# A change to a kernel

A Trainium2 kernel in raw Bass. Each change is traced through the code before it is run; then its result is given, and at the end why.

## The inputs

From the reference program:

~~~python
D_MODEL = 1024
BATCH = 1
SEQ = 256
DEPTH = 2
DEC_BATCH = 8
DEC_SEQ = 1
PAST_LEN = 256
PAGE_SIZE = 128
S5_WIDTH = D_MODEL // 4
S5_GROUP = 16
S5_GROUPS = S5_WIDTH // S5_GROUP
S5_STATE = 64
SB_HEADS = 4
SB_HEAD_DIM = 64
SB_WIDTH = SB_HEADS * SB_HEAD_DIM
SB_BLOCK = 128
SB_BIAS_INIT = -7.0
RET_WIDTH = D_MODEL - S5_WIDTH - SB_WIDTH
RET_HEADS = 4
RET_DV = RET_WIDTH // RET_HEADS
RET_DK = RET_DV // 2
RET_QK = RET_HEADS * RET_DK
RET_CHUNK = 128
ROPE_BASE = 10000.0
D_FF = 2816
CONV_W = 3
LN_EPS = 1e-5
RMS_EPS = 1e-6
ALPHA = (2.0 * DEPTH) ** 0.25
BETA = (8.0 * DEPTH) ** -0.25
SPLITS = [S5_WIDTH, SB_WIDTH, SB_WIDTH, SB_WIDTH, RET_QK, RET_QK, RET_WIDTH, RET_WIDTH]
D_IN = sum(SPLITS)
kernel_name = "hybrid_s5_stickbreak_retention_convffn_step"
F32 = jnp.float32
~~~

The reference program's inputs, by name, type and shape:

~~~text
x_prompt: float32 [1, 256, 1024]
x_sample: float32 [8, 1, 1024]
cache_k: float32 [2, 20, 128, 4, 64]
cache_v: float32 [2, 20, 128, 4, 64]
state_s5_re: float32 [2, 8, 16, 64]
state_s5_im: float32 [2, 8, 16, 64]
state_ret: float32 [2, 8, 4, 64, 128]
state_conv: float32 [2, 8, 2, 5632]
page_table: int32 [8, 2]
ln_in_g: float32 [1024]
ln_in_b: float32 [1024]
w_in: float32 [2, 1024, 2560]
s5_lambda_re: float32 [2, 16, 64]
s5_lambda_im: float32 [2, 16, 64]
s5_log_step: float32 [2, 16]
s5_b_re: float32 [2, 16, 64, 16]
s5_b_im: float32 [2, 16, 64, 16]
s5_c_re: float32 [2, 16, 16, 64]
s5_c_im: float32 [2, 16, 16, 64]
s5_d: float32 [2, 256]
s5_w_glu: float32 [2, 256, 256]
norm_a_g: float32 [2, 256]
norm_b_g: float32 [2, 256]
sb_logit_bias: float32 [2, 4]
ret_gn_g: float32 [2, 512]
ret_gn_b: float32 [2, 512]
w_out: float32 [2, 1024, 1024]
ln1_g: float32 [2, 1024]
ln1_b: float32 [2, 1024]
ffn_w_up: float32 [2, 1024, 5632]
ffn_conv_w: float32 [2, 3, 5632]
ffn_conv_b: float32 [2, 5632]
ffn_w_down: float32 [2, 2816, 1024]
ln2_g: float32 [2, 1024]
ln2_b: float32 [2, 1024]
~~~

## The kernel

This version passes the check below. Parts that the changes do not touch are left out, as marked.

~~~python
import math
from contextlib import ExitStack
import numpy as np
import concourse.bass as bass
from concourse import mybir
F32 = mybir.dt.float32
F32R = mybir.dt.float32r
ALU = mybir.AluOpType
ACT = mybir.ActivationFunctionType
P = 128
SEQ, NS = 256, 8
T = SEQ + NS
DEPTH, D_MODEL, D_FF = 2, 1024, 2816
KT = D_MODEL // P
FT = D_FF // P
HEADS, DH, DV = 4, 64, 128
PAGES, PAGE, POOL = 2, 128, 20
ALPHA = (2.0 * DEPTH) ** 0.25
# ... lines 19 to 22 left out
U, QB_, KB, VB_, QC, KC, VC, GC = 0, 2, 4, 6, 8, 10, 12, 16
N_IN, N_OUT, N_UP = 20, KT, 2 * FT
N_DOWN = KT * FT // 8
UNITS = N_IN + N_OUT + N_UP + N_DOWN
RING = 5
RAW, RAW_UP = 3, 2
RAWS = [RAW, RAW_UP, RAW, RAW_UP]
GB = T + 2
UP = N_IN + N_OUT
SPLIT = [i for i in range(N_IN, UNITS) if not UP <= i < UP + RAW_UP]
SPLITS = len(SPLIT)
# ... lines 34 to 50 stand in the diff
for _n, _w in PER.items():
    COL[_n] = _at
    _at += _w
PER_LAYER = _at - 2 * KT
N_VEC = 2 * KT + DEPTH * PER_LAYER
CONSTS = ["mean_v", "mean_d", "ident", "tri", "ones", "mask", "mean_w"]
# ... lines 57 to 64 left out
def hybrid_step(nc, A, O):
    with ExitStack() as ctx:
        sems = {}
        def S(name):
            if name not in sems:
                sems[name] = ctx.enter_context(nc.semaphore(name))
            return sems[name]
# ... lines 72 to 81 left out
        hb = at("hb", [P, N_IN, T])
# ... lines 83 to 90 left out
        VBC = at("VBC", [P, NS, DV])
# ... lines 92 to 104 left out
        ring = at("ring", [P, RING, 8, P])
# ... lines 106 to 135 left out
        sq2 = at("sq2", [P, 2, T])
        sg = sq2
        rs2 = at("rs2", [P, T])
        lnr = at("lnr", [P, T])
        sqt = at("sqt", [P, 3, T])
        acc = at("acc", [P, 2, T])
        rms2 = at("rms2", [P, 2, T], over=("sqt", 0))
        ysb = at("ysb", [P, 2, 256], over=("sqt", 0))
        sqa = at("sqa", [P, 2, T], over=("acc", 0))
# ... lines 145 to 161 left out
        gcol = at("gcol", [P, RAW, 2])
# ... lines 163 to 166 left out
        ps = ctx.enter_context(nc.psum_tensor("ps", [P, 8, 512], F32))
        def pv(L, name, i=0, n=1):
            c = L * PER_LAYER + COL[name] + i
            return vec[:, c:c + n]
        PER_LN = {"lnc": 1, "lnd": KT, "lnsq": KT, "lnmean": 1, "lnvar": 1, "lnmu2": 1,
                  "lnv": 1, "lnln": 1, "lnr": 1, "xn": KT, "zg": KT, "nmr": 1}
        def needq(eng, name, q, k):
            eng.wait_ge(S(name), q * PER_LN[name] + k)
# ... lines 175 to 179 left out
            def did(self, ins, name=None):
                name = name or self.own
                ins.then_inc(S(name), 1)
                self.n[name] = self.n.get(name, 0) + 1
                self.last = (name, self.n[name])
            def settle(self):
                if self.last:
                    self.eng.wait_ge(S(self.last[0]), self.last[1])
        def need(eng, name, L, k):
            eng.wait_ge(S(name), L * PERL[name] + k)
        def in_bank(i):
            return i if i < RAW else (i + 1) % 2
        PERL = {"in_evac": N_IN - RAW, "x": KT, "xo": KT // 2, "turns1": HJ, "lnacc1": 3,
                "lnacc2": 2,  "z": 16, "cf": 1, "s5st": 1, "tph": 2, "tab": 4, "cneg": 1, "bu": 4, "buev": 4,
                "s5rd": 2, "s5x": 2, "s5y": 2, "yd": 2, "gelu": 1,
                "glu": 2, "sig": 1, "ya": 1, "sqa": 1, "rms": 2, "rmsl": 1, "rmsr": 1, "cata": 2,
                "qk": 1, "trk": 1, "kd": 1, "trv": 2, "vt": 2, "trvb": 1, "vbt": 1,
                "vb": 2, "vbev": 2, "rin": 4, "ri": 4, "rstate": 1, "rso": 1, "srg": 1, "sr": 1, "qs": 5,
                "rsq": 1, "otev": 1, "rot": 1, "osamp": 1, "ro": 4, "oev": 4, "gmean": 4, "gd": 4, "gsq": 4,
                "gvar": 4, "gv1": 1, "gr": 1, "gsil": 2,
# ... lines 200 to 206 left out
        def by_pool(i):
            return i in (N_IN, N_IN + 1) or (i >= UP + N_UP and i % 2 == 0)
# ... lines 209 to 214 left out
        def ring_slot(n):
            return n % RING
        def sample_rows(bank, cols):
            return ps[:, bank, 0:cols].rearrange("p (k r) -> p k r", r=32)
        block = ctx.enter_context(nc.Block())
        @block.sync
# ... lines 221 to 226 stand in the diff
                    need(sp, "s5y", L - 1, 2)
                    need(sp, "cf", L - 1, 1)
                    need(sp, "glu", L - 1, 2)
                    need(sp, "bu", L - 1, 4)
                    sp.wait_ge(S("dve_x0"), L * 2)
                    sp.dma_start(s5in[:], A["s5in"][L]).then_inc(S("ld_s5in"), 16)
                    sp.dma_start(s5b[:], A["s5b"][L]).then_inc(S("ld_s5b"), 16)
                sp.dma_start(s5c[:], A["s5c"][L]).then_inc(S("ld_s5c"), 16)
                sp.dma_start(s5x0[:], A["s5x0"][L]).then_inc(S("ld_x0"), 16)
                sp.dma_start(wglu[:], A["wglu"][L]).then_inc(S("ld_wglu"), 16)
            def unit(L, i):
                n = L * UNITS + i
                if n >= RING:
                    former = n - RING
                    if former % UNITS in SPLIT:
# ... lines 242 to 248 stand in the diff
                    idx = sp.value_load(pidx[0:1, s:s + 1], min_val=0, max_val=POOL - 1)
                    src = A[what][L][bass.ds(idx, 1)].rearrange("a p c -> p (a c)")
                    sp.dma_start(kv[:, s // PAGES, s % PAGES], src).then_inc(S("ld_kv"), 16)
            for L in range(DEPTH):
                for i in range(4):
                    unit(L, i)
                    if L == 0 and i == 0:
                        sp.dma_start(s5b[:], A["s5b"][0]).then_inc(S("ld_s5b"), 16)
                        sp.dma_start(vec[:, 2 * KT:], A["vec"][:, 2 * KT:]).then_inc(S("ld_vec"), 16)
                if L == 0:
                    layer_params(0)
                    sp.dma_start(pidx[:], A["pages"]).then_inc(S("ld_pages"), 16)
                    sp.dma_start(cst[:, 2:], A["cst"][:, 2:]).then_inc(S("ld_cst"), 16)
                    sp.dma_start(rope[:], A["rope"]).then_inc(S("ld_tabs"), 16)
                    sp.dma_start(dtab[:], A["dtab"]).then_inc(S("ld_tabs"), 16)
                    sp.dma_start(kdec[:], A["kdec"]).then_inc(S("ld_tabs"), 16)
                    sp.dma_start(gam[:], A["gam"]).then_inc(S("ld_tabs"), 16)
                    sp.wait_ge(S("ld_pages"), 16)
                else:
                    sp.wait_ge(S("used"), UNITS * L)
                    need(sp, "spre", L - 1, 1)
                    sp.wait_ge(S("st_prev"), 16 * L)
                for i in range(4, 13):
# ... lines 272 to 274 left out
                    if i == 8:
                        sp.dma_start(SR[:], A["sret"][L]).then_inc(S("ld_sr"), 16)
                sp.dma_start(prev[:], A["prev"][L]).then_inc(S("ld_prev"), 16)
                need(sp, "sbzs", L, 1)
                for i in range(13, UNITS):
                    unit(L, i)
                    if i < 17:
# ... lines 282 to 291 stand in the diff
            mm = nc.tensor.matmul
            holder = {}
            def claim(bank, reader, L, k):
                if bank in holder:
                    h = holder[bank]
                    (needr if h[0] == "rawh" else needq if h[0] in PER_LN else need)(pe, *h)
                holder[bank] = (reader, L, k)
                return ps[:, bank]
            def unit_ready(n):
                pe.wait_ge(S(f"ld_w{ring_slot(n)}"), 16 * (n // RING + 1))
            def tile8(L, i, out, rhs, ready=None):
                n = L * UNITS + i
                unit_ready(n)
                for k in range(8):
                    if ready:
                        ready(k)
                    ins = mm(out, ring[:, ring_slot(n), k], rhs(k), start=(k == 0), stop=(k == 7))
                E.did(ins, "used")
            def split_product(out, i, b, hi, lo, start, stop):
                wh, wl = w_hi[:, split_slot(i), b], w_lo[:, split_slot(i), b]
                mm(out, wh, hi, start=start, stop=False)
                mm(out, wh, lo, start=False, stop=False)
                return mm(out, wl, hi, start=False, stop=stop)
            def ln_shift(q):
                bank = claim(4, "lnd", q, KT)
                E.did(mm(bank[:, 0:T], C["mean_v"], z[:, 0], start=True, stop=True), "lnc")
            def sum_banks(q):
                if q < 2 * DEPTH:
                    return claim(5, "rawh", q, 1), claim(6, "lnv", q, 1)
                return claim(5, "xn", q, KT), claim(6, "lnv", q, 1)
            def ln_most(q, b1, b2):
                need(pe, "lnacc1", 0, q + 1)
                mm(b1[:, 0:T], C["mean_d"], acc[:, 0], start=True, stop=False)
                need(pe, "lnacc2", 0, q)
                mm(b2[:, 0:T], C["mean_d"], acc[:, 1], start=True, stop=False)
            def ln_last(q, b1, b2):
                needq(pe, "lnd", q, KT)
                E.did(mm(b1[:, 0:T], C["mean_d"], z[:, KT - 1], start=False, stop=True), "lnmean")
                needq(pe, "lnsq", q, KT)
                E.did(mm(b2[:, 0:T], C["mean_d"], sqt[:, (KT - 1) % 3], start=False, stop=True), "lnvar")
# ... lines 332 to 335 left out
            def raw_unit(q, i):
                return q // 2 * UNITS + (UP if q % 2 else 0) + i
            def raw_tile(q, i, k, out):
                ins = mm(out[:, 0:GB], ring[:, ring_slot(raw_unit(q, i)), k], zgs[q % 2][:, k], start=(k == 0),
                         stop=(k == KT - 1))
                if k == KT - 1:
# ... lines 342 to 351 stand in the diff
                            need(pe, "lnacc1", 0, 1)
                            mm(b1[:, 0:T], C["mean_d"], acc[:, 0], start=True, stop=False)
                        if t == KT - 1:
                            E.did(mm(b1[:, 0:T], C["mean_d"], z[:, t], start=False, stop=True), "lnmean")
                        needq(pe, "lnsq", q, t + 1)
                        E.did(mm(b2[:, 0:T], C["mean_d"], sqt[:, t % 3], start=(t == 0), stop=(t == KT - 1)),
                              "lnvar" if t == KT - 1 else "lnsq_pe")
                else:
                    for k in range(KT):
# ... lines 361 to 364 left out
                        needq(pe, "zg", q, k + 1)
                        raw_tile(q, 0, k, out)
            def raw_next(q, i):
                out = claim(i, "rawh", q, i + 1)
                unit_ready(raw_unit(q, i))
                for k in range(KT):
                    raw_tile(q, i, k, out)
            def s5_b(L, hf, c):
                pe.wait_ge(S("ld_s5b"), 16 * (L + 1))
                needr(pe, "rawh", 2 * L, hf + 1)
                for jj in range(HJ):
                    bank = claim(4 + jj, "buev", L, 2 * hf + c + 1)
                    ins = mm(bank[:, 0:T], s5b[32 * jj:32 * jj + 32, c, hf * P:(hf + 1) * P],
                             hb[32 * jj:32 * jj + 32, U + hf], start=True, stop=True)
                E.did(ins, "bu")
            def s5_c(L, hf):
# ... lines 381 to 384 left out
                bank = claim(2, "yd", L, hf + 1)
                for c, X in enumerate((P1, P3)):
                    for jj in range(HJ):
                        mm(bank[32 * jj:32 * jj + 32, 0:SEQ], cf[:, c, hf * HJ + jj], X[:, jj, 0:SEQ],
                           start=(c == 0), stop=(c == 1), tile_position=(0, 32 * jj))
                for c in range(2):
                    for jj in range(HJ):
                        j = hf * HJ + jj
                        ins = mm(bank[32 * jj:32 * jj + 32, SEQ:T], s5c[:, c, j], s5o[:, c, j, 1:NS + 1],
                                 start=(c == 0), stop=(c == 1), tile_position=(0, 32 * jj))
                E.did(ins, "s5y")
            def s5_glu(L):
                need(pe, "gelu", L, 1)
                pe.wait_ge(S("ld_wglu"), 16 * (L + 1))
                for m in range(2):
                    bank = claim(2 + m, "sig", L, 1)
                    for k in range(2):
                        ins = mm(bank[:, 0:T], wglu[:, k, m * P:(m + 1) * P], yg[:, k],
                                 start=(k == 0), stop=(k == 1))
                    E.did(ins, "glu")
            def rms(L, sq, wait, reader, name, b):
                need(pe, wait, L, 1)
                bank = claim(b, reader, L, 1)
                for k in range(2):
                    ins = mm(bank[:, 0:T], C["mean_w"], sq[:, k], start=(k == 0), stop=(k == 1))
                E.did(ins, name)
            def transposes(L):
                need(pe, "in_evac", L, VC + 4 - RAW)
                for tt in range(2):
                    bank = claim(4 + tt, "vt", L, tt + 1)
                    for h in range(HEADS):
                        ins = nc.tensor.transpose(bank[:, h * P:(h + 1) * P],
                                                  hb[:, VC + h, tt * P:(tt + 1) * P], C["ident"])
# ... lines 418 to 424 stand in the diff
                            ins = mm(bank[32 * h:32 * h + 32, b * DV:(b + 1) * DV], v, C["ident"], start=True, stop=True,
                                     tile_position=(0, 32 * h))
                    E.did(ins, "vb")
            def k_transposes(L):
                need(pe, "qk", L, 1)
                bank = claim(2, "kd", L, 1)
                for tt in range(2):
                    for half in range(2):
                        ins = nc.tensor.transpose(bank[:, tt * 256 + half * P:tt * 256 + (half + 1) * P],
                                                  hb[:, KC + half, tt * P:(tt + 1) * P], C["ident"])
                E.did(ins, "trk")
            def causal(bank, h, k0, q0):
                r = slice(64 * (h % 2), 64 * (h % 2) + 64)
                kk, qq = hb[r, k0 + h // 2], hb[r, q0 + h // 2]
                mm(bank[:, 0:SEQ], kk[:, 0:P], qq[:, 0:SEQ], start=True, stop=True)
                return mm(bank[:, SEQ:DEC], kk[:, P:SEQ], qq[:, P:SEQ], start=True, stop=True)
            def ret_inner(L):
                need(pe, "qk", L, 1)
                banks = [claim(4 + h, "ri", L, h + 1) for h in range(HEADS)]
                for k0, q0, o0, o1 in ((0, 0, 0, SEQ), (P, P, SEQ, DEC)):
                    for half in range(2):
                        for h in range(HEADS):
                            r = slice(32 * h, 32 * h + 32)
                            ins = mm(banks[h][:, o0:o1], hb[r, KC + half, k0:k0 + P], hb[r, QC + half, q0:SEQ],
                                     start=(half == 0), stop=(half == 1))
                            if k0 and half:
                                E.did(ins, "rin")
            def ret_state(L):
                need(pe, "kd", L, 1)
                need(pe, "vt", L, 2)
                bank = claim(3, "rso", L, 1)
                for h in range(HEADS):
                    o = bank[64 * (h % 2):64 * (h % 2) + 64, (h // 2) * DV:(h // 2 + 1) * DV]
                    for tt in range(2):
                        ins = mm(o, KD[:, tt, 64 * h:64 * h + 64], VT[:, tt, h * DV:(h + 1) * DV],
                                 start=(tt == 0), stop=(tt == 1))
                E.did(ins, "rstate")
            def ret_samples(L):
                need(pe, "srg", L, 1)
                need(pe, "qs", L, 5)
                bank = claim(2, "osamp", L, 1)
                for half in range(2):
                    mm(bank[:, 256:288], C["ones"], qkd[:, half].rearrange("p b h -> p (b h)"),
                       start=(half == 0), stop=(half == 1))
                for bl in range(2):
                    for half in range(2):
                        for g in range(4):
                            ins = mm(bank[32 * g:32 * g + HEADS, bl * DV:(bl + 1) * DV], qsd[:, half, 2 * g + bl],
                                     SR[:, 2 * g + bl, half], start=(half == 0), stop=(half == 1),
                                     tile_position=(0, 32 * g))
                E.did(ins, "rsq")
            def ret_samples_turn(L):
                need(pe, "otev", L, 1)
                bank = claim(6, "osamp", L, 1)
# ... lines 479 to 481 left out
            def ret_out(L):
                need(pe, "vt", L, 2)
                for h in range(HEADS):
                    need(pe, "ri", L, h + 1)
                    bank = claim(OUT_BANK[h], "oev", L, h + 1)
                    mm(bank[:, 0:SEQ], VT[:, 0, h * DV:(h + 1) * DV], RI[:, h, 0:SEQ], start=True, stop=False)
                    E.did(mm(bank[:, P:SEQ], VT[:, 1, h * DV:(h + 1) * DV], RI[:, h, SEQ:DEC], start=False, stop=True),
                          "ro")
            def gn_means(L):
                need(pe, "osamp", L, 1)
                for h in range(HEADS):
                    need(pe, "oev", L, h + 1)
                    bank = claim(4 + h, "gd", L, h + 1)
                    E.did(mm(bank[:, 0:T], C["mean_v"], Oh[:, h], start=True, stop=True), "gmean")
            def gn_vars(L):
                for h in range(HEADS):
                    need(pe, "gsq", L, h + 1)
                    bank = claim(4 + h, "gv1", L, 1)
                    E.did(mm(bank[:, 0:T], C["mean_v"], sqo[:, h], start=True, stop=True), "gvar")
            def vb_transposes(L):
                need(pe, "in_evac", L, VB_ + 2 - RAW)
                bank = claim(3, "vbt", L, 1)
                for tt in range(2):
                    for ht in range(2):
                        ins = nc.tensor.transpose(bank[:, tt * 256 + ht * P:tt * 256 + (ht + 1) * P],
                                                  hb[:, VB_ + ht, tt * P:(tt + 1) * P], C["ident"])
# ... lines 508 to 515 stand in the diff
                need(pe, "qb", L, 2)
                pe.wait_ge(S("ld_kv"), 16 * NS * PAGES * (2 * L + 1))
                bank = claim(2, "zrow", L, 1)
                for bl in range(2):
                    for ht in range(2):
                        for g in range(4):
                            k = 2 * bl + ht
                            ins = mm(bank[32 * g:32 * g + 32, 0:2 * P].rearrange("p (a c) -> p a c", a=2),
# ... lines 524 to 526 left out
            def sb_sample_turn(L):
                need(pe, "zrow", L, 1)
                bank = claim(3, "zs", L, 1)
# ... lines 530 to 532 left out
            def sb_tails(L):
                need(pe, "spl", L, 1)
                for h in range(HEADS):
                    bank = claim(4 + h, "zsub", L, h + 1)
                    s0, s1 = SPL[:, h * DEC:h * DEC + SEQ], SPL[:, h * DEC + SEQ:(h + 1) * DEC]
                    mm(bank[:, 0:SEQ], C["tri"], s0, start=True, stop=False)
                    mm(bank[:, P:SEQ], C["ones"], s1, start=False, stop=True)
                    E.did(mm(bank[:, SEQ:DEC], C["tri"], s1, start=True, stop=True), "sbs")
                bank = claim(3, "zsubs", L, 1)
                s0, s1 = SPL[:, 4 * DEC:4 * DEC + 32], SPL[:, 4 * DEC + 32:4 * DEC + 64]
                mm(bank[:, 0:32], C["tri"], s0, start=True, stop=False)
                mm(bank[:, 0:32], C["ones"], s1, start=False, stop=True)
                E.did(mm(bank[:, 32:64], C["tri"], s1, start=True, stop=True), "sbss")
            def sb_values(L):
                need(pe, "w", L, 1)
                need(pe, "vbt", L, 1)
                for ht in range(2):
                    bank = claim(6 + ht, "ybev", L, ht + 1)
                    for h in (2 * ht, 2 * ht + 1):
# ... lines 552 to 554 left out
                        mm(o[:, 0:SEQ], VBt[:, 0, 64 * h:64 * h + 64], w0, start=True, stop=False,
                           tile_position=(0, r))
                        ins = mm(o[:, P:SEQ], VBt[:, 1, 64 * h:64 * h + 64], w1, start=False, stop=True,
                                 tile_position=(0, r))
                    E.did(ins, "sby")
            def sb_sample_values(L):
                need(pe, "w", L, 1)
                pe.wait_ge(S("ld_kv"), 16 * NS * PAGES * (2 * L + 2))
                bank = claim(3, "ysev", L, 1)
                for bl in range(2):
                    for pg in range(PAGES):
                        for g in range(4):
                            b = 2 * g + bl
                            wc = 4 * DEC + 32 * pg + 4 * b
                            ins = mm(bank[32 * g:32 * g + HEADS, 256 * bl:256 * bl + 256], Z[:, wc:wc + HEADS],
                                     kv[:, b, pg], start=(pg == 0), stop=(pg == 1), tile_position=(0, 32 * g))
                E.did(ins, "sbys")
            def sb_values_turn(L):
                need(pe, "ysev", L, 1)
                bank = claim(3, "ybs", L, 1)
                for bl in range(2):
                    for ht in range(2):
# ... lines 577 to 585 stand in the diff
                for i in range(1, RAW):
                    raw_next(2 * L, i)
                    if i == at_["b00"]:
                        s5_b(L, 0, 0)
                for i in range(RAW, N_IN):
                    out = claim(in_bank(i), "in_evac", L, i - RAW + 1)[:, 0:T]
                    tile8(L, i, out, lambda k: x[:, k],
                          (lambda k: need(pe, "x", L, k + 1)) if i == RAW else None)
# ... lines 594 to 597 left out
                    if i == at_["ss"]:
                        sb_sample_scores(L)
                    if i == at_["sc"]:
# ... lines 601 to 604 left out
                    if i == at_["c0"]:
                        s5_c(L, 0)
                    if i == at_["vbt"]:
                        vb_transposes(L)
                    if i == at_["tails"]:
                        sb_tails(L)
                    if i == at_["c1"]:
                        s5_c(L, 1)
                    if i == at_["glu"]:
                        s5_glu(L)
                    if L == 0 and i == at_["vt"]:
                        transposes(L)
                    if i == at_["inner"]:
# ... lines 618 to 623 stand in the diff
                        sb_sample_values(L)
                    if i == at_["rsq"]:
                        ret_samples(L)
                    if i == at_["rt"]:
                        ret_samples_turn(L)
                    if i == at_["yt"]:
                        sb_values_turn(L)
                    if L > 0 and i == at_["vt"]:
# ... lines 632 to 638 stand in the diff
                    if i == at_["rms"]:
                        rms(L, sqa, "sqa", "rmsl", "rms", 2)
                        rms(L, sq2, "sqb", "rmsl", "rms", 3)
                    if i == at_["gvar"]:
                        gn_vars(L)
                ret_state(L)
                outs = [claim(OUT_AT[i], "z", L, i + 1)[:, 0:T] for i in range(3)]
                for k in range(KT):
                    for i in range(3):
                        if k == 0:
                            wait_low(pe, L, N_IN + i)
                        need(pe, "cat_lo_dve" if k > 3 else "cat_lo_pool", L, k % 4 + 1)
                        ins = split_product(outs[i], N_IN + i, k, cat_hi[:, k], cat_lo[:, k], k == 0, k == KT - 1)
                        if k == KT - 1:
                            E.did(ins, "used")
                for i in range(3, N_OUT):
                    out = claim(OUT_AT[i % 4], "z", L, i + 1)[:, 0:T]
                    wait_low(pe, L, N_IN + i)
                    for k in range(KT):
                        ins = split_product(out, N_IN + i, k, cat_hi[:, k], cat_lo[:, k], k == 0, k == KT - 1)
# ... lines 659 to 665 left out
                for i in range(RAW_UP, N_UP):
                    out, u = claim(i % 4, "up_free", L, i + 1)[:, 0:T], UP + i
# ... lines 668 to 673 left out
                for m in range(KT):
                    out = claim(m % 4, "z", L, 8 + m + 1)[:, 0:T]
# ... lines 676 to 690 left out
            ln_sums(2 * DEPTH)
# ... lines 692 to 702 left out
        def bcast(ap, shape, axis):
            return ap.unsqueeze(axis).to_broadcast(shape)
        @block.scalar
        def _(act):
            E = Engine(act, "act_step")
            f = nc.scalar.activation
            def split_hi(L, i):
                n = L * UNITS + i
                act.wait_ge(S(f"ld_w{ring_slot(n)}"), 16 * (n // RING + 1))
                if SPLIT.index(i) < SRING:
                    need(act, "sbys", L, 1)
                else:
                    former = SPLIT[SPLIT.index(i) - SRING]
                    act.wait_ge(S("used"), L * UNITS + former + 1)
                E.did(nc.scalar.copy(w_hi[:, split_slot(i)], ring[:, ring_slot(n)]), "w_hi")
            def logs():
                nc.scalar.preload_act_table_set("natural_log_exp_and_others")
            def square(q, t):
# ... lines 721 to 724 left out
                E.did(f(sqt[:, t % 3], z[:, t], ACT.Square), "lnsq")
# ... lines 726 to 772 left out
            def ln_up(L):
# ... lines 774 to 777 left out
                needq(act, "xn", q - 1, KT)
                act.wait_ge(S("st_kv"), 16 * (L + 1))
                def between(t):
                    if t == 2:
                        split_hi(L, N_IN + 7)
                    if t in (4, 5):
                        split_hi(L, UP + RAW_UP + t - 4)
                ln_scaled(q, gb, between)
                act.wait_ge(S("st_sr"), 16 * (L + 1))
                def upper(t):
# ... lines 788 to 791 left out
                    E.did(nc.scalar.copy(x_hi[:, t], x[:, t]), "x_hi")
                for t in range(1, KT, 2):
                    needq(act, "xn", q, t + 1)
# ... lines 795 to 808 left out
            def ln_end():
                q = 2 * DEPTH
                logs()
                needq(act, "xn", q - 1, KT)
                for t in range(KT):
                    needq(act, "lnd", q, t + 1)
                    square(q, t)
                rate(q)
                g, b = pv(DEPTH - 1, "ln2_g", 0, 8), pv(DEPTH - 1, "ln2_b", 0, 8)
                for t in range(KT):
                    needq(act, "xn", q, t + 1)
# ... lines 820 to 832 left out
            def s5_tables(L, hf):
# ... lines 834 to 838 left out
                E.did(f(TS, TS, ACT.Sin, scale=TWO_PI_IN), "tab")
                E.did(f(TC, TC, ACT.Sin, bias=halfpi[:], scale=-TWO_PI_IN), "tab")
# ... lines 841 to 843 left out
            def s5_evac(L, hf, c):
# ... lines 845 to 847 left out
                E.did(nc.scalar.copy((BR, BI)[c], ps[:, 4:8, 0:T]), "buev")
# ... lines 849 to 855 left out
            def sb_logs(L):
                logs()
# ... lines 858 to 860 left out
                E.did(f(SPL[:], SPL[:], ACT.Ln, bias=1.0), "spe")
            def v_tokens(L):
                for tt in range(2):
                    need(act, "trv", L, tt + 1)
                    E.did(nc.scalar.copy(VT[:, tt], ps[:, 4 + tt]), "vt")
# ... lines 866 to 872 stand in the diff
                E.did(nc.scalar.copy(cat_hi[:, k], cat[k]), "cat_hi")
            def gate(L, p):
                need(act, "up_free", L, 2 * p + 2)
                c = conv[:, (2 * p + 1) % CSLOTS]
                E.did(f(c, c, ACT.Silu), "fs")
            def hidden_hi(L, p):
# ... lines 879 to 881 left out
                E.did(nc.scalar.copy(hff_hi[:, p], conv[:, (2 * p + 1) % CSLOTS]), "hff_hi")
            act.dma_start(s5in[:], A["s5in"][0]).then_inc(S("ld_s5in"), 16)
            act.dma_start(vec[:, 0:2 * KT], A["vec"][:, 0:2 * KT]).then_inc(S("ld_vec0"), 16)
            act.dma_start(steps[:], A["steps"]).then_inc(S("ld_steps"), 16)
            logs()
# ... lines 887 to 889 left out
            for L in range(DEPTH):
                at_ = AT[L]
                ln_in(L)
                for i in range(RAW, N_IN):
                    tile_done(act, L, i)
                    if L > 0 and i == RAW:
                        act.wait_ge(S("st_kv"), 16 * L)
                    E.did(nc.scalar.copy(hb[:, i], ps[:, in_bank(i), 0:T]), "in_evac")
                    if i == 3:
                        E.settle()
                        needr(act, "rawh", 2 * L, RAW)
                        need(act, "qz0", L, 1)
                        for c in range(2):
                            r = slice(64 * c, 64 * c + 64)
                            E.did(nc.scalar.copy(qz[r, :, c:c + 103:34].rearrange("p g (b h) -> p g b h", b=2),
# ... lines 905 to 910 left out
                    if L == 0 and i == RAW:
# ... lines 912 to 916 left out
                    if i == at_["ss"]:
# ... lines 918 to 921 left out
                    if i == at_["sc"]:
                        need(act, "zst", L, 1)
                        E.did(nc.scalar.copy(Z[:, 4 * DEC:4 * DEC + 64].rearrange("p (k r) -> p k r", r=8),
                                             sample_rows(3, 2 * P)[:, :, 0:8]), "zs")
                        sb_first(L)
                    if i == at_["vbt"]:
                        need(act, "trvb", L, 1)
                        E.did(nc.scalar.copy(VBt[:], ps[:, 3].rearrange("p (a b) -> p a b", a=2)), "vbt")
                        E.settle()
                        act.dma_start(O["kv"][L], hb[:, KB:KB + 4]).then_inc(S("st_kv"), 16)
                    if i == at_["tab"]:
                        s5_tables(L, 1)
                    if i == at_["logs"]:
                        sb_logs(L)
                    if i == at_["srg"]:
                        act.wait_ge(S("ld_sr"), 16 * (L + 1))
                        act.wait_ge(S("ld_tabs"), 64)
                        E.did(nc.scalar.mul(SR[:], SR[:], gam[:, 0:1]), "srg")
                    if i == at_["c1"]:
                        need(act, "zmin", L, 1)
                        E.did(f(Z[:], Z[:], ACT.Exp), "wexp")
                        need(act, "yd", L, 2)
                        E.did(f(yg[:], yd[:], ACT.Gelu_apprx_tanh), "gelu")
                    if i == at_["glu"]:
                        need(act, "glu", L, 2)
# ... lines 947 to 952 stand in the diff
                    if i == at_["rsq"]:
                        need(act, "rsq", L, 1)
# ... lines 955 to 969 stand in the diff
                        need(act, "ybev", L, 2)
                        need(act, "ybs", L, 1)
                        E.did(f(sq2[:], yb[:], ACT.Square), "sqb")
                        for h in range(HEADS):
                            need(act, "gd", L, h + 1)
                            E.did(f(sqo[:, h], Oh[:, h], ACT.Square), "gsq")
                    if i == at_["rms"]:
                        need(act, "rms", L, 2)
# ... lines 978 to 980 left out
                        split_hi(L, N_IN + 2)
                    if i == at_["gvar"]:
                        for k in range(4):
                            branch_hi(L, k)
                        need(act, "gvar", L, HEADS)
# ... lines 986 to 993 left out
                split_hi(L, N_IN + 3)
# ... lines 995 to 997 left out
                E.did(nc.scalar.copy(RSO[:], ps[:, 3, 0:2 * DV].rearrange("p (a b) -> p a b", a=2)), "rso")
                for u in (N_IN + 4, N_IN + 5, N_IN + 6):
                    split_hi(L, u)
                act.wait_ge(S("rso"), L + 1)
                act.dma_start(O["rprompt"][L], RSO[:]).then_inc(S("st_rso"), 16)
                ln_up(L)
                for i in range(N_UP):
# ... lines 1005 to 1017 left out
                    split_hi(L, UP + i + 4)
# ... lines 1019 to 1022 left out
                for d in range(4, N_DOWN):
                    split_hi(L, UP + N_UP + d)
                    if L + 1 < DEPTH:
                        if d in S5_ACT:
                            s5_params(L + 1, S5_ACT.index(d))
                            if d == S5_ACT[2]:
                                neg_c(L + 1)
                        for jj in range(HJ):
                            if d == TURNS_AT[1][jj]:
                                s5_turns_up(L + 1, jj)
# ... lines 1033 to 1045 stand in the diff
            E.did(nc.vector.memset(rnd[:], ROUND), "eps_set")
            E.did(nc.vector.memset(qsd[:], 0.0))
            E.did(nc.vector.memset(ps[:, 5], 0.0), "eps_set")
            E.settle()
            def seq(*makers):
                for m in makers:
                    E.settle()
                    E.did(m())
            def ln_diff(q, t):
                if q > 0:
                    E.settle()
                E.did(tt(z[:, t], z[:, t], ps[:, 4, 0:T], ALU.subtract), "lnd")
                if q > 0:
                    ln_add(q, t)
            def ln_add(q, t):
                if 0 < t < KT - 1:
                    E.settle()
                    E.did(tt(acc[:, 0], z[:, 0] if t == 1 else acc[:, 0], z[:, t], ALU.add),
# ... lines 1064 to 1069 left out
            def raw_sum(q, i):
                E.did(tt(raw_out(q, i), ps[:, i, 0:T], lnr[:], ALU.mult))
# ... lines 1072 to 1075 left out
            def ln_rate(q):
                needq(dve, "lnmu2", q, 1)
                needq(dve, "lnvar", q, 1)
                E.settle()
                E.did(tt(lnr[:], ps[:, 6, 0:T], rs2[:], ALU.subtract), "lnv")
            def ln_center(q, t0, t1):
                mean = bcast(ps[:, 5, 0:T], [P, t1 - t0, T], 1)
                E.did(tt(z[:, t0:t1], z[:, t0:t1], mean, ALU.subtract))
            def ln_nmr(q):
                needq(dve, "lnr", q, 1)
                E.settle()
                E.did(stt(rs2[:], ps[:, 5, 0:T], -1.0, lnr[:], ALU.mult, ALU.mult), "nmr")
            def ln_xn(t):
                E.did(tt(z[:, t], z[:, t], lnr[:], ALU.mult), "xn")
            def ln_tail_in(L):
                q = 2 * L
                ln_rate(q)
                needq(dve, "zg", q, KT)
                needq(dve, "lnsq", q, KT)
                ln_center(q, 0, 3)
# ... lines 1096 to 1098 left out
                for t in range(3):
                    ln_xn(t)
                ln_center(q, 3, KT)
                raw_add(q, 0)
                E.settle()
                for t in range(3, KT):
                    ln_xn(t)
                for i in range(1, RAW):
# ... lines 1107 to 1110 left out
            def ln_tail_up(L):
                q = 2 * L + 1
                needq(dve, "zg", q, KT)
                needq(dve, "lnsq", q, KT)
                needq(dve, "lnmu2", q, 1)
                ln_center(q, 0, 5)
                ln_rate(q)
                ln_center(q, 5, KT)
                ln_nmr(q)
                g, b = pv(L, "ln1_g", 0, 8), pv(L, "ln1_b", 0, 8)
                def low(t):
                    need(dve, "x_hi", L, t + 1)
                    E.did(tt(x_lo[:, t], x[:, t], x_hi[:, t].bitcast(F32), ALU.subtract), "x_lo")
                for t in range(0, KT, 2):
                    ln_xn(t)
                    ln_xn(t + 1)
                    needq(dve, "xn", q, t + 1)
# ... lines 1128 to 1133 left out
                low(KT - 2)
                low(KT - 1)
                for i in range(RAW_UP):
                    if i > 0:
                        raw_columns(q, i)
# ... lines 1139 to 1163 stand in the diff
                E.did(tt(w_lo[:, slot], ring[:, ring_slot(L * UNITS + i)], w_hi[:, slot].bitcast(F32), ALU.subtract),
                      "w_lo_dve")
            def gated(L, p):
                need(dve, "fs", L, p + 1)
                c = conv[:, (2 * p + 1) % CSLOTS]
                E.did(tt(c, conv[:, 2 * p % CSLOTS], c, ALU.mult), "prod")
            lr, li = s5in[:, 0], s5in[:, 1]
            dt, ldr, t4, n, r, sn, cs, ab, den, t0, t1, t2, t3 = (disc[:, i] for i in range(13))
# ... lines 1172 to 1174 left out
            def s5_rates(L):
# ... lines 1176 to 1178 left out
                seq(lambda: tt(t0, li, dt, ALU.mult))
            def s5_angle(L):
                seq(lambda: ts(n, t0, 1.0 / TWO_PI, ROUND, ALU.mult, ALU.add),
                    lambda: ts(n, n, -ROUND, None, ALU.add),
                    lambda: stt(r, n, -TWO_PI_HI, t0, ALU.mult, ALU.add),
# ... lines 1184 to 1187 left out
            def s5_turns(L):
                seq(lambda: ts(fhi[:], r, 1.0 / TWO_PI, ROUND_15, ALU.mult, ALU.add),
                    lambda: ts(fhi[:], fhi[:], -ROUND_15, None, ALU.add),
                    lambda: ts(t1, r, 1.0 / TWO_PI, None, ALU.mult))
                E.settle()
                E.did(tt(flo[:], t1, fhi[:], ALU.subtract), "turned")
            def s5_den(L):
                seq(lambda: tt(den, lr, lr, ALU.mult),
                    lambda: tt(t1, li, li, ALU.mult),
                    lambda: tt(den, den, t1, ALU.add),
                    lambda: nc.vector.reciprocal(den, den))
            def s5_factor(L):
# ... lines 1200 to 1205 left out
                E.did(ts(t0, are[:], -1.0, None, ALU.add))
                E.did(tt(t2, aim[:], li, ALU.mult))
                E.did(tt(t3, aim[:], lr, ALU.mult))
                E.settle()
                E.did(tt(t1, t0, lr, ALU.mult))
                E.did(tt(t4, t0, li, ALU.mult))
                E.settle()
                E.did(tt(t1, t1, t2, ALU.add))
                E.did(tt(t3, t3, t4, ALU.subtract))
                E.settle()
                E.did(tt(fre[:], t1, den, ALU.mult))
                E.did(tt(fim[:], t3, den, ALU.mult))
            def s5_readout(L):
                need(dve, "cneg", L, 1)
                fr, fi = (bcast(v[:], [P, J, 32], 2) for v in (fre, fim))
# ... lines 1221 to 1227 left out
                E.did(tt(cf[:, 1], cf[:, 1], cft[:, 1], ALU.subtract), "cf")
            def s5_phases(L, hf, part=None):
# ... lines 1230 to 1232 left out
                st = bcast(steps[:], [P, HJ, SEQ], 1)
                fh = bcast(fhi[:, hf * HJ:(hf + 1) * HJ], [P, HJ, SEQ], 2)
                fl = bcast(flo[:, hf * HJ:(hf + 1) * HJ], [P, HJ, SEQ], 2)
# ... lines 1236 to 1238 left out
                if part in (1, None):
                    seq(lambda: tt(p, p, q, ALU.subtract),
# ... lines 1241 to 1244 left out
                if part in (3, None):
                    E.settle()
                    E.did(tt(p, p, q, ALU.subtract), "tph" if L == 0 else None)
# ... lines 1248 to 1580 left out
        def _(pool):
# ... lines 1582 to 1598 left out
            for L in range(DEPTH):
                need(pool, "s5st", L, 1)
                pool.dma_start(O["s5"][L], s5o[:]).then_inc(S("st_s5"), 16)
# ... lines 1602 to 1606 left out
                pool.dma_start(O["rsample"][L], SR[:]).then_inc(S("st_sr"), 16)
                ln_squares(2 * L + 1)
                need(pool, "spre", L, 1)
                pool.dma_start(O["convprev"][L], prev[:, :, 1]).then_inc(S("st_prev"), 16)
# ... lines 1611 to 1617 left out
                pool.dma_start(O["conv"][L], cout[:]).then_inc(S("st_conv"), 16)
# ... lines 1619 to 1625 left out
            for name in ("st_s5", "st_prev", "st_conv"):
                pool.wait_ge(S(name), 16 * DEPTH)
# ... lines 1628 to 1699 left out
_OUTS = {"y": (P, KT, T), "kv": (DEPTH, P, 4, T), "s5": (DEPTH, P, 2, J, NS + 1), "rprompt": (DEPTH, P, 2, DV),
         "rsample": (DEPTH, P, NS, 2, DV), "conv": (DEPTH, P, N_UP, 10), "convprev": (DEPTH, P, N_UP, NS)}
def kernel(**inputs):
# ... lines 1703 to 1706 left out
    A = {k: nc.dram_tensor(f"in_{k}", v.shape, mybir.dt.from_np(v.dtype), kind="ExternalInput").ap()
         for k, v in arrays.items()}
    O = {k: nc.dram_tensor(f"out_{k}", s, F32, kind="ExternalOutput").ap() for k, s in _OUTS.items()}
# ... lines 1710 to 1725 left out
~~~

## The check

Each version is built for the chip and then run in the instruction-level simulator with its race detector on. The run must end, and the outputs must be finite and agree with the reference within bounds. A version can fail by a data race, a semaphore race, a deadlock, NaN or inf, wrong values, a read of memory that it has not written, or a refusal by the build. The simulator fills memory that was never written with NaN and refuses most reads of bytes that still belong to an earlier tile.

## Change 1, to the kernel above

~~~diff
--- before.py
+++ after.py
@@ -34,17 +34,20 @@
 SRING = 4
 OUT_BANK = [4, 5, 6, 7]
 OUT_AT = [1, 2, 0, 3]
+VB_BANK = [4, 2]
+WARM = [4, 3]
+Y_PARTS = [[(0, 3), (3, 6)], [(6, 8)]]
 CSLOTS = 8
 S5_ACT = [4, 6, 8]
 S5_DVE = [1, 3, 4, 5, 8, 9]
 PHASES_AT = [6, 10, 12, 14]
 TURNS_AT = [[5, 6, 6, 7], [16, 17, 18, 19]]
-AT = [{"b00": 3, "b01": 4, "ss": 6, "sc": 7, "tab": 8, "vbt": 8, "b10": 9, "b11": 10, "c0": 10, "logs": 10, "srg": 12,
-       "tails": 14, "c1": 15, "glu": 16, "inner": 17, "kt": 17, "values": 17, "sv": 17, "rsq": 17, "vt": 16,
-       "rt": 18, "yt": 18, "out": 18, "vb": 18, "gmean": 18, "rms": 18, "gvar": 18},
+AT = [{"b00": 3, "b01": 4, "ss": 6, "sc": 7, "tab": 8, "vbt": 8, "b10": 9, "b11": 11, "c0": 11, "logs": 10, "srg": 12,
+       "tails": 15, "c1": 16, "vt": 16, "glu": 17, "inner": 17, "kt": 17, "vb": 17, "values": 17, "sv": 17, "rsq": 17,
+       "rt": 18, "yt": 18, "out": 18, "gmean": 18, "rms": 18, "gvar": 18},
       {"b00": 2, "b01": 3, "ss": 4, "tab": 4, "sc": 5, "b10": 6, "b11": 7, "c0": 7, "logs": 7, "vbt": 8, "srg": 12,
-       "tails": 10, "c1": 11, "glu": 13, "inner": 13, "kt": 13, "values": 14, "sv": 14, "rsq": 14, "vt": 15,
-       "rt": 15, "yt": 15, "out": 16, "vb": 17, "gmean": 17, "rms": 17, "gvar": 18}]
+       "tails": 11, "c1": 11, "glu": 13, "inner": 13, "kt": 13, "values": 14, "sv": 14, "rsq": 14, "vt": 15,
+       "rt": 15, "yt": 15, "out": 16, "vb": 16, "gmean": 17, "rms": 17, "gvar": 18}]
 PER = {"norm_a_g": 2, "norm_b_g": 2, "gn_g": 4, "gn_b": 4, "ln1_g": 8, "ln1_b": 8, "ln2_g": 8,
        "ln2_b": 8, "s5_d": 2, "cw0": N_UP, "cw1": N_UP, "cw2": N_UP, "cb": N_UP, "bias": HEADS, "biasr": 1}
 COL, _at = {}, 2 * KT
@@ -221,6 +224,7 @@
         def _(sp):
             sp.dma_start(cst[:, 0:2], A["cst"][:, 0:2]).then_inc(S("ld_means"), 16)
             sp.dma_start(z[:, 0:KT // 2], A["xT"][:, 0:KT // 2]).then_inc(S("ld_xa"), 16)
+            sp.dma_start(ring[:, 0, 0:KT // 2], A["units"][0][:, 0:KT // 2]).then_inc(S("ld_wa"), 16)
             sp.dma_start(z[:, KT // 2:], A["xT"][:, KT // 2:]).then_inc(S("ld_xb"), 16)
             def layer_params(L):
                 if L > 0:
@@ -242,7 +246,8 @@
                         wait_low(sp, former // UNITS, former % UNITS)
                     else:
                         sp.wait_ge(S("used"), former + 1)
-                sp.dma_start(ring[:, ring_slot(n)], A["units"][n]).then_inc(S(f"ld_w{ring_slot(n)}"), 16)
+                k = KT // 2 if n == 0 else 0
+                sp.dma_start(ring[:, ring_slot(n), k:], A["units"][n][:, k:]).then_inc(S(f"ld_w{ring_slot(n)}"), 16)
             def pages(L, what, part=0, parts=1):
                 n = NS * PAGES // parts
                 for s in range(part * n, (part + 1) * n):
@@ -282,10 +287,10 @@
                         pages(L, "vpool", i - 13, 4)
                     if i == UP + N_UP // 2 and L + 1 < DEPTH:
                         layer_params(L + 1)
-            for t in (0, KT // 2):
-                need(sp, "x", DEPTH, t + KT // 2)
-                sp.dma_start(O["y"][:, t:t + KT // 2], x[:, t:t + KT // 2]).then_inc(S("st_y"), 16)
-            sp.wait_ge(S("st_y"), 32)
+            for t0, t1 in Y_PARTS[0]:
+                need(sp, "x", DEPTH, t1)
+                sp.dma_start(O["y"][:, t0:t1], x[:, t0:t1]).then_inc(S("st_y"), 16)
+            sp.wait_ge(S("st_y"), 16 * len(Y_PARTS[0]))
         @block.tensor
         def _(pe):
             E = Engine(pe, "pe_step")
@@ -342,10 +347,15 @@
                     E.did(ins, "used")
             def raw_first(q):
                 out = claim(0, "rawh", q, 1)
-                unit_ready(raw_unit(q, 0))
+                if q == 0:
+                    pe.wait_ge(S("ld_wa"), 16)
+                else:
+                    unit_ready(raw_unit(q, 0))
                 if q == 0:
                     b1, b2 = sum_banks(q)
                     for t in range(KT):
+                        if t == KT // 2:
+                            unit_ready(0)
                         needq(pe, "zg", q, t + 1)
                         raw_tile(q, 0, t, out)
                         if t == KT - 2:
@@ -418,7 +428,7 @@
                     E.did(ins, "trv")
             def v_samples(L):
                 for half in range(2):
-                    bank = claim(2 + half, "vbev", L, half + 1)
+                    bank = claim(VB_BANK[L] + half, "vbev", L, half + 1)
                     for b in range(4):
                         for h in range(HEADS):
                             v = hb[:, VC + h, SEQ + 4 * half + b:SEQ + 4 * half + b + 1].to_broadcast([P, 32])
@@ -508,8 +518,8 @@
                 E.did(ins, "trvb")
             def sb_scores(L):
                 needr(pe, "rawh", 2 * L, RAW)
-                need(pe, "in_evac", L, KB + 2 - RAW)
                 for h in range(HEADS):
+                    need(pe, "in_evac", L, KB + 1 + h // 2 - RAW)
                     bank = claim(4 + h, "zev", L, h + 1)
                     E.did(causal(bank, h, KB, QB_), "sbz")
             def sb_sample_scores(L):
@@ -577,9 +587,15 @@
                         c = (2 * bl + ht) * P
                         ins = nc.tensor.transpose(bank[:, c:c + P], ysb[:, bl, ht * P:(ht + 1) * P], C["ident"])
                 E.did(ins, "yst")
+            def warm(n):
+                for _ in range(n):
+                    mm(ps[:, 7, 0:T], acc[:, 0, 0:P], acc[:, 0], start=True, stop=True)
+            pe.wait_ge(S("warm"), 1)
+            warm(WARM[0])
             pe.wait_ge(S("ld_means"), 16)
             pe.wait_ge(S("ld_xa"), 16)
             ln_shift(0)
+            warm(WARM[1])
             for L in range(DEPTH):
                 at_ = AT[L]
                 raw_first(2 * L)
@@ -618,6 +634,8 @@
                         ret_inner(L)
                     if i == at_["kt"]:
                         k_transposes(L)
+                    if L == 0 and i == at_["vb"]:
+                        v_samples(L)
                     if i == at_["values"]:
                         sb_values(L)
                     if i == at_["sv"]:
@@ -632,7 +650,7 @@
                         transposes(L)
                     if i == at_["out"]:
                         ret_out(L)
-                    if i == at_["vb"]:
+                    if L > 0 and i == at_["vb"]:
                         v_samples(L)
                     if i == at_["gmean"]:
                         gn_means(L)
@@ -866,7 +884,7 @@
             def v_spread(L):
                 for half in range(2):
                     need(act, "vb", L, half + 1)
-                    E.did(nc.scalar.copy(VBC[:, 4 * half:4 * half + 4], ps[:, 2 + half].rearrange("p (b e) -> p b e", b=4)),
+                    E.did(nc.scalar.copy(VBC[:, 4 * half:4 * half + 4], ps[:, VB_BANK[L] + half].rearrange("p (b e) -> p b e", b=4)),
                           "vbev")
             def branch_hi(L, k):
                 need(act, *branch_done(L, k))
@@ -947,6 +965,8 @@
                         E.did(f(sg[:], ps[:, 2:4, 0:T], ACT.Sigmoid), "sig")
                     if L == 0 and i == at_["vt"]:
                         v_tokens(L)
+                    if L == 0 and i == at_["vb"]:
+                        v_spread(L)
                     if i == at_["sv"]:
                         need(act, "sbys", L, 1)
                         E.did(nc.scalar.copy(ysb[:], ps[:, 3].rearrange("p (a b) -> p a b", a=2)), "ysev")
@@ -955,15 +975,20 @@
                         E.did(nc.scalar.copy(ots[:], ps[:, 2, 0:2 * DV]), "otev")
                         need(act, "ya", L, 1)
                         E.did(f(sqa[:], yg[:], ACT.Square), "sqa")
+                        if L == 0:
+                            split_hi(L, N_IN)
+                            split_hi(L, N_IN + 1)
                     if L > 0 and i == at_["vt"]:
                         v_tokens(L)
                     if i == at_["out"]:
-                        split_hi(L, N_IN)
+                        if L > 0:
+                            split_hi(L, N_IN)
                         for h in range(HEADS):
                             need(act, "ro", L, h + 1)
                             E.did(nc.scalar.copy(Oh[:, h, 0:SEQ], ps[:, OUT_BANK[h], 0:SEQ]), "oev")
-                        split_hi(L, N_IN + 1)
-                    if i == at_["vb"]:
+                        if L > 0:
+                            split_hi(L, N_IN + 1)
+                    if L > 0 and i == at_["vb"]:
                         v_spread(L)
                     if i == at_["gmean"]:
                         logs()
@@ -1033,13 +1058,18 @@
                         if d == 20:
                             s5_tables(L + 1, 0)
             ln_end()
+            for t0, t1 in Y_PARTS[1]:
+                need(act, "x", DEPTH, t1)
+                act.dma_start(O["y"][:, t0:t1], x[:, t0:t1]).then_inc(S("st_ya"), 16)
             for name in ("st_kv", "st_rso", "st_sr"):
                 act.wait_ge(S(name), 16 * DEPTH)
+            act.wait_ge(S("st_ya"), 16 * len(Y_PARTS[1]))
         @block.vector
         def _(dve):
             E = Engine(dve, "dve_step")
             tt, ts, stt = nc.vector.tensor_tensor, nc.vector.tensor_scalar, nc.vector.scalar_tensor_tensor
             cp = nc.vector.tensor_copy
+            E.did(nc.vector.memset(acc[:, 0], 0.0), "warm")
             E.did(nc.vector.memset(eps_all[:, 0:1], LN_EPS), "eps_set")
             E.did(nc.vector.memset(eps_all[:, 1:2], RMS_EPS), "eps_set")
             E.did(nc.vector.memset(halfpi[:], math.pi / 2), "eps_set")
@@ -1139,25 +1169,16 @@
                         raw_sum(q, i)
                     raw_add(q, i)
             def ln_tail(q):
-                needq(dve, "lnmu2", q, 1)
-                needq(dve, "lnsq", q, 4)
-                def center(t0, t1):
-                    mean = bcast(ps[:, 5, 0:T], [P, t1 - t0, T], 1)
-                    E.did(tt(z[:, t0:t1], z[:, t0:t1], mean, ALU.subtract))
-                E.settle()
-                center(0, 2)
-                needq(dve, "lnvar", q, 1)
-                E.did(tt(lnr[:], ps[:, 6, 0:T], rs2[:], ALU.subtract), "lnv")
+                ln_rate(q)
                 needq(dve, "lnsq", q, KT)
-                center(2, 5)
+                ln_center(q, 0, 3)
                 needq(dve, "lnr", q, 1)
-                E.settle()
-                for t in range(5):
-                    E.did(tt(z[:, t], z[:, t], lnr[:], ALU.mult), "xn")
-                center(5, KT)
-                E.settle()
-                for t in range(5, KT):
-                    E.did(tt(z[:, t], z[:, t], lnr[:], ALU.mult), "xn")
+                for t0, t1, t2 in ((0, 3, 5), (3, 5, KT), (5, KT, KT)):
+                    E.settle()
+                    for t in range(t0, t1):
+                        ln_xn(t)
+                    if t2 > t1:
+                        ln_center(q, t1, t2)
             def split_lo(L, i):
                 need(dve, "w_hi", L, SPLIT.index(i) + 1)
                 slot = split_slot(i)
~~~

### Trace

1. Hunks in order.
- Constants: `VB_BANK`, `WARM`, `Y_PARTS`. In `AT`, layer 0 moves b11, c0, tails, c1, glu and vb; layer 1 moves tails and vb.
- SP: the first half of unit 0 goes to ring slot 0 on `ld_wa`, and the rest on `ld_w0`. y parts 0-3 and 3-6 stay on SP.
- PE: `raw_first` waits `ld_wa`, then unit 0 at t=4. `v_samples` uses `VB_BANK[L]`. `sb_scores` waits per head. `warm` matmuls write bank 7 from `acc[:, 0]`. `v_samples` is called earlier for L=0.
- ACT: `v_spread` follows the bank. Layer 0 runs `split_hi` of units 20 and 21 at "rsq". y part 6-8 moves here on `st_ya`.
- DVE: memset of `acc[:, 0]` raises `warm`. `ln_tail` is rewritten.

2. Unit 0. The DMAs cover k 0..3 and k 4..7 of slot 0, which are disjoint. PE waits `ld_wa` 16 before t=0 and `unit_ready(0)`, i.e. `ld_w0` >= 16, before t=4. `n // RING + 1` still counts one `ld_w0` DMA for n=0. Slot 0 is refilled by n=5 after `used` >= 1, which is raised at k=7, after both waits. Two semaphores keep the partial increments of the two DMAs apart. The split is sound.

3. `sb_scores`. Head h reads tile `KB + h//2`. Tile i raises `in_evac` to i-RAW+1. For h=0,1 that is 4-3+1 = 2 and the code asks `KB + 1 + 0 - RAW` = 2. For h=2,3 it is 3 and 3. Q tile 2 is covered by rawh RAW and tile 3 by `in_evac` 1. Exact.

4. `v_samples`, L=0, i=17. PE order is glu (2,3), inner (4..7), kt (2), vb (4,5), values (6,7). The claim on 4 and 5 waits `ri` 1 and 2. Could that block? `sb_values` claims 6 and 7 right after and already waited `ri` 3 and 4 there, so no later producer is newly required. ACT at 17 does `sig`, then `v_spread` on banks 4,5, then `ysev`; PE supplies glu, vb and sbys in that order. `ret_out` next claims 4 and 5 and waits `vbev`. The V tiles were awaited by `transposes` at 16. Bank 2 passes kd to osamp to rmsl without vb, and each claim names its reader.

5. L=1, vb at 16. `ret_out` comes first and its claim of bank 6 waits `osamp`; bank 3 waits `ybs`. ACT runs "out" and then `v_spread` at 16, matching PE. The DVE order that produces `ybs` is left out.

6. `split_hi` in layer 0. Unit 20 needs unit 15 used, and unit 21 needs unit 16; both precede the branch at 17. `need(act, "sbys", L, 1)` still guards the slots, and the `w_hi` count keeps SPLIT order. What else shares those bytes is left out.

7. Outputs. SP waits x >= 16+3 and 16+6; ACT waits 16+8. `ln_end` walks t in order over all eight tiles on ACT, so the counts mean tiles, if the left-out lines raise `x` there. The column ranges 0-3, 3-6 and 6-8 cover all 8 tiles, and `st_ya` 16 is awaited.

8. `ln_tail`, q=4. The removed waits are `lnmu2`, `lnsq` 4 and `lnvar`. `ln_rate` waits `lnmu2` and `lnvar` and settles. `lnsq` KT precedes the first z write. PE's read of z[7] for `lnmean` precedes `lnvar` on the in-order queue. Trips: scale 0..2, center 3..4; settle, scale 3..4, center 5..7; settle, scale 5..7. Each tile is centered once and scaled once, with `xn` reaching 8. This holds.

9. `warm`, first call. DVE runs `memset(acc[:, 0], 0.0)` with `warm` +1; PE waits `warm` >= 1, then four matmuls read `acc[:, 0, 0:P]` as weights and `acc[:, 0]` as 264 moving columns. Output is 264 fp32 in one bank, SBUF in and PSUM out, all legal. Bank 7 has no earlier user; its next writer after the warm calls is PE's own `s5_b` with `start=True`. The DVE memset of PSUM touches bank 5 only.

10. `warm`, second call. Order on PE: `ln_shift(0)` raises `lnc` on its own matmul; then `warm(3)` reads `acc[:, 0]` three more times and increments nothing. Who writes `acc[:, 0]` next? `ln_add`: `E.did(tt(acc[:, 0], z[:, 0] if t == 1 else acc[:, 0], ...))` on DVE, for q=0 as well, since `raw_first` waits `lnacc1` 1 and consumes `acc[:, 0]`. What must DVE have seen? `ln_diff(0, t)` reads bank 4, so `lnc`; `ln_add` itself has only `E.settle()`, a wait on DVE's own semaphore.

11. Does anything raised after the warm matmuls reach DVE first? Candidates are `lnsq_pe` at t=0 and `used` of unit 0. `lnsq_pe` frees `sqt` slots for the squaring engine. Nothing printed makes DVE's sum of z wait on either, and `lnacc1` runs the other way. For q > 0 the question is moot, because waits on later PE results intervene. The call site of `ln_add` for q=0 is left out; the helper itself carries no PE wait. The Trainium skill's overview says engines run independently and unsynchronized access to one memory is a hazard, and `lnc`, raised on `ln_shift`'s own matmul, says only that `ln_shift` and earlier matmuls completed.

12. In time, three 264-column matmuls probably end before DVE finishes eight subtractions, and the product lands in unread bank 7. Values would thus stay right; a detector of unordered accesses would still report the write against the pending reads.

13. Weighing. The ring split, head waits and `ln_tail` close on printed lines. The second `warm` leaves PE reads of `acc[:, 0]` that no printed semaphore orders before DVE's first `ln_add`. A left-out wait near that call could close it, which keeps some chance of passing. The forecast is a data race on `acc[:, 0]` early in layer 0.

Verdict before the run: it fails with a data race (chance of passing: 42 in 100).

### Result

The version failed with a data race.

~~~text
RaceCondition: Single-core race (core 0)
WRITE(acc_105) without proper synchronization with prior op READ(acc_105) which is PE instruction #8, but this WRITE is only synchronized with PE instructions through #5.
Prior Instruction I-1515 :  PE Matmult out=[dt.float32@ps_set+3584:[[4096, 128], [1, 264]]] in=[dt.float32@acc_105_set:[[528, 128], [1, 264]], dt.float32@acc_105_set:[[528, 128], [1, 128]]] start_tensor_calc=True stop_tensor_calc=True tile_size=(128, 128) tile_position=(0, 0) 
Current Instruction I-8175 : DVE TensorTensor wait:S[lnd]>=8 out=[dt.float32@acc_105_set:[[528, 128], [1, 264]]] in=[dt.float32@z_70_set:[[2112, 128], [1, 264]], dt.float32@z_70_set+264:[[2112, 128], [1, 264]]] op=AluOpType.add  update:S[dve_step]++1
~~~

## Trying a fix

Steps 10 and 11 found it: PE #8 is the last matmul of `warm(WARM[1])`, reading `acc_105`; DVE's `ln_add` write waits only `lnd` >= 8 and knows PE through #5, `ln_shift(0)`. DVE needs a completion count from #8; raising `warm` to 2 keeps the matmuls.

~~~diff
--- before.py
+++ after.py
@@ -590,5 +590,6 @@
             def warm(n):
                 for _ in range(n):
-                    mm(ps[:, 7, 0:T], acc[:, 0, 0:P], acc[:, 0], start=True, stop=True)
+                    ins = mm(ps[:, 7, 0:T], acc[:, 0, 0:P], acc[:, 0], start=True, stop=True)
+                return ins
             pe.wait_ge(S("warm"), 1)
             warm(WARM[0])
@@ -596,5 +597,5 @@
             pe.wait_ge(S("ld_xa"), 16)
             ln_shift(0)
-            warm(WARM[1])
+            warm(WARM[1]).then_inc(S("warm"), 1)
             for L in range(DEPTH):
                 at_ = AT[L]
@@ -1089,4 +1090,6 @@
                     ln_add(q, t)
             def ln_add(q, t):
+                if q == 0 and t == 1:
+                    dve.wait_ge(S("warm"), 2)
                 if 0 < t < KT - 1:
                     E.settle()
~~~

The last warm matmul raises `warm` from 1 to 2 after PE's own wait for 1, so the two increments are ordered. DVE waits for 2 before its first `acc[:, 0]` sum, which covers PE #6 to #8. PE waits for nothing from that sum before #8, so no cycle arises. The remaining risk is a second fault in the moved layer entries or the earlier `split_hi` and `v_spread`, whose shared bytes are partly left out. Chance of passing: 80 in 100.

The patched version passed the check.

The run confirms that `warm` >= 2 orders DVE's first `acc[:, 0]` sum behind the second warm call; the patched version was not run on a chip. The patch cures the fault and keeps all seven warm matmuls. It gives up letting that sum overlap the last three. Another place to mend is the operand of `warm`, which could be written memory that is reused only after a later awaited PE count. No run tested the other hunks alone.

## Why change 1 failed

An engine's wait orders only the PE work up to the increment that it counts. The Trainium skill's tensor-engine page says matmuls complete in program order, so an increment on the last one covers the earlier ones, while `lnc` covers nothing queued behind `ln_shift(0)`. Before the change there was no `warm`, so no PE read of `acc[:, 0]` came before its first sum.

On a chip the reads are unordered too, but the product goes to bank 7, which the printed code overwrites with `start=True` before reading. Outputs would likely stay right (not run).

The trace in hindsight. Steps 9 to 11 decided it: step 10 found the unmarked `warm(3)` after `lnc`, and step 11 found no later PE increment that DVE awaits. Both hold.

The message settles step 11's doubt about the left-out call site: the write is synchronized with PE only through #5, so no earlier wait on DVE covers #8 either. The `lnd` >= 8 on the instruction is a wait on DVE's own count. Step 12's estimate about timing remains not run, though its point about the unread product fits the code. Steps 4 to 7 rested partly on left-out lines; the patched version keeps those hunks and passed. The trace named no second fault, and the run showed none.

To carry over. When matmuls without an increment are added, find the next writer of their SBUF operand and check that it is ordered, directly or through another engine, behind a PE completion increment issued with or after the last of them.
